# Moving the upper half of the expert token gather from ScalarE to VectorE, with the ScalarE expert loop rolled and the VectorE one unrolled

A Trainium2 kernel in raw Bass, reviewed for correctness before it was run.

## The reference

~~~python
import math
import jax, jax.numpy as jnp
from jax import lax
import numpy as np
D_MODEL = 1024
BATCH = 1
SEQ = 128
DEPTH = 2
DEC_BATCH = 1
DEC_SEQ = 512
PAST_LEN = 128
GRID_W = 64
D_CONV = 512
CONV_WIDTH = 31
N_HEADS = 4
HEAD_DIM = 64
V_DIM = 2 * HEAD_DIM
D_QK = N_HEADS * 2 * HEAD_DIM
D_ATTN = N_HEADS * V_DIM
D_MIX = D_CONV + D_ATTN
D_IN = 2 * D_CONV + 2 * D_QK + D_ATTN
N_EXPERTS = 16
EC_FACTOR = 2
D_EXPERT = 1024
ROPE_BASE = 10000.0
ROPE_AXIS = HEAD_DIM // 2
EPS = 1e-6
Q_BLOCK = 128
kernel_name = "hymba_conformer_diffattn_ec_dit_step"
def rms_norm(x, g):
    x32 = x.astype(jnp.float32)
    y = x32 * lax.rsqrt(jnp.mean(x32 * x32, axis=-1, keepdims=True) + EPS)
    return y.astype(x.dtype) * g
def modulation(cvec, w_mod, b_mod):
    m = jax.nn.silu(cvec) @ w_mod + b_mod
    return jnp.split(m, 6, axis=-1)
def axial_rope_tables(T):
    rows = T // GRID_W
    row = jnp.repeat(jnp.arange(rows, dtype=jnp.float32), GRID_W)
    col = jnp.tile(jnp.arange(GRID_W, dtype=jnp.float32), rows)
    inv = ROPE_BASE ** (-jnp.arange(0, ROPE_AXIS, 2, dtype=jnp.float32) / ROPE_AXIS)
    ar = row[:, None] * inv
    ac = col[:, None] * inv
    shp = (1, T, 1, 1, ROPE_AXIS // 2)
    return (jnp.cos(ar).reshape(shp), jnp.sin(ar).reshape(shp),
            jnp.cos(ac).reshape(shp), jnp.sin(ac).reshape(shp))
def rotate_half_pairs(x, cos, sin):
    n = x.shape[-1] // 2
    x1, x2 = x[..., :n], x[..., n:]
    cos = cos.astype(x.dtype)
    sin = sin.astype(x.dtype)
    return jnp.concatenate([x1 * cos - x2 * sin, x2 * cos + x1 * sin], axis=-1)
def apply_axial_rope(x, rope):
    cos_r, sin_r, cos_c, sin_c = rope
    return jnp.concatenate([rotate_half_pairs(x[..., :ROPE_AXIS], cos_r, sin_r),
                            rotate_half_pairs(x[..., ROPE_AXIS:], cos_c, sin_c)], axis=-1)
def diff_attention(q, k, v, lam):
    B, S = q.shape[0], q.shape[1]
    nb = S // Q_BLOCK
    qb = q.reshape(B, nb, Q_BLOCK, N_HEADS, 2, HEAD_DIM).transpose(1, 0, 2, 3, 4, 5)
    scale = HEAD_DIM ** -0.5
    def one_block(qi):
        s = jnp.einsum('bqhcd,bkhcd->bchqk', qi, k).astype(jnp.float32) * scale
        p = jax.nn.softmax(s, axis=-1)
        a = p[:, 0] - lam * p[:, 1]
        return jnp.einsum('bhqk,bkhv->bqhv', a.astype(v.dtype), v)
    o = lax.map(one_block, qb)
    return o.transpose(1, 0, 2, 3, 4).reshape(B, S, N_HEADS, V_DIM)
def conv_module(a, g, conv_w, conv_b, ln_g, ln_b):
    u = a * jax.nn.sigmoid(g)
    u = lax.conv_general_dilated(
        u, conv_w[:, None, :].astype(u.dtype), window_strides=(1,),
        padding=[(CONV_WIDTH // 2, CONV_WIDTH // 2)],
        dimension_numbers=('NWC', 'WIO', 'NWC'), feature_group_count=D_CONV) + conv_b
    u32 = u.astype(jnp.float32)
    mu = jnp.mean(u32, axis=-1, keepdims=True)
    var = jnp.mean((u32 - mu) ** 2, axis=-1, keepdims=True)
    un = ((u32 - mu) * lax.rsqrt(var + EPS)).astype(u.dtype) * ln_g + ln_b
    return jax.nn.silu(un)
def expert_choice(h, w_router, w_gate, w_up, w_down):
    B, T, D = h.shape
    C = EC_FACTOR * T // N_EXPERTS
    aff = jax.nn.softmax(jnp.einsum('btd,de->bte', h, w_router).astype(jnp.float32), axis=-1)
    gsel, idx = lax.top_k(aff.transpose(0, 2, 1), C)
    xs = jax.vmap(lambda hb, ib: hb[ib])(h, idx)
    hid = jax.nn.silu(jnp.einsum('becd,edf->becf', xs, w_gate)) * jnp.einsum('becd,edf->becf', xs, w_up)
    ye = jnp.einsum('becf,efd->becd', hid, w_down) * gsel[..., None].astype(h.dtype)
    return jax.vmap(lambda yb, ib: jnp.zeros((T, D), yb.dtype).at[ib.reshape(-1)].add(yb.reshape(-1, D)))(ye, idx)
def trunk_layer(x, cvec, layer_idx, rope, ctx_k, ctx_v, norm1_g, w_mod, b_mod, w_in, conv_w, conv_b,
                conv_ln_g, conv_ln_b, lambda_q1, lambda_k1, lambda_q2, lambda_k2, subln_g, w_out,
                norm2_g, w_router, w_gate, w_up, w_down):
    B, T, _ = x.shape
    sh1, sc1, g1, sh2, sc2, g2 = modulation(cvec, w_mod, b_mod)
    h = rms_norm(x, norm1_g) * (1 + sc1) + sh1
    z = h @ w_in
    conv_a, conv_g, q, k, v = jnp.split(
        z, [D_CONV, 2 * D_CONV, 2 * D_CONV + D_QK, 2 * D_CONV + 2 * D_QK], axis=-1)
    q = q.reshape(B, T, N_HEADS, 2, HEAD_DIM)
    k = k.reshape(B, T, N_HEADS, 2, HEAD_DIM)
    v = v.reshape(B, T, N_HEADS, V_DIM)
    if rope is None:
        keys, vals = k, v
    else:
        q = apply_axial_rope(q, rope)
        keys = jnp.concatenate([apply_axial_rope(k, rope), ctx_k.astype(k.dtype)], axis=1)
        vals = jnp.concatenate([v, ctx_v.astype(v.dtype)], axis=1)
    lam_init = 0.8 - 0.6 * math.exp(-0.3 * layer_idx)
    lam = (jnp.exp(jnp.sum(lambda_q1.astype(jnp.float32) * lambda_k1.astype(jnp.float32)))
           - jnp.exp(jnp.sum(lambda_q2.astype(jnp.float32) * lambda_k2.astype(jnp.float32))) + lam_init)
    o = diff_attention(q, keys, vals, lam)
    o = rms_norm(o, subln_g) * (1.0 - lam_init)
    mix = jnp.concatenate([conv_module(conv_a, conv_g, conv_w, conv_b, conv_ln_g, conv_ln_b),
                           o.reshape(B, T, D_ATTN)], axis=-1)
    x = x + g1 * (mix @ w_out)
    h2 = rms_norm(x, norm2_g) * (1 + sc2) + sh2
    x = x + g2 * expert_choice(h2, w_router, w_gate, w_up, w_down)
    return x, k, v
def setup_inputs(seed: int = 0) -> dict:
    key = jax.random.key(seed)
    ks = jax.random.split(key, 32)
    def nrm(k, shape, scale):
        return jax.random.normal(k, shape, jnp.float32) * scale
    gain = lambda k, shape: 1.0 + nrm(k, shape, 0.01)
    return {
        "x_prompt": nrm(ks[0], (BATCH, SEQ, D_MODEL), 1.0),
        "x_sample": nrm(ks[1], (DEC_BATCH, DEC_SEQ, D_MODEL), 1.0),
        "c": nrm(ks[2], (DEC_BATCH, D_MODEL), 1.0),
        "cache_k": nrm(ks[3], (DEC_BATCH, DEPTH, PAST_LEN, N_HEADS, 2, HEAD_DIM), 1.0),
        "cache_v": nrm(ks[4], (DEC_BATCH, DEPTH, PAST_LEN, N_HEADS, V_DIM), 1.0),
        "c_ctx": nrm(ks[5], (D_MODEL,), 1.0),
        "norm1_g": gain(ks[6], (DEPTH, D_MODEL)),
        "w_mod": nrm(ks[7], (DEPTH, D_MODEL, 6 * D_MODEL), 0.5 * D_MODEL ** -0.5),
        "b_mod": nrm(ks[8], (DEPTH, 6 * D_MODEL), 0.02),
        "w_in": nrm(ks[9], (DEPTH, D_MODEL, D_IN), D_MODEL ** -0.5),
        "conv_w": nrm(ks[10], (DEPTH, CONV_WIDTH, D_CONV), CONV_WIDTH ** -0.5),
        "conv_b": nrm(ks[11], (DEPTH, D_CONV), 0.02),
        "conv_ln_g": gain(ks[12], (DEPTH, D_CONV)),
        "conv_ln_b": nrm(ks[13], (DEPTH, D_CONV), 0.02),
        "lambda_q1": nrm(ks[14], (DEPTH, HEAD_DIM), 0.1),
        "lambda_k1": nrm(ks[15], (DEPTH, HEAD_DIM), 0.1),
        "lambda_q2": nrm(ks[16], (DEPTH, HEAD_DIM), 0.1),
        "lambda_k2": nrm(ks[17], (DEPTH, HEAD_DIM), 0.1),
        "subln_g": gain(ks[18], (DEPTH, V_DIM)),
        "w_out": nrm(ks[19], (DEPTH, D_MIX, D_MODEL), D_MIX ** -0.5),
        "norm2_g": gain(ks[20], (DEPTH, D_MODEL)),
        "w_router": nrm(ks[21], (DEPTH, D_MODEL, N_EXPERTS), D_MODEL ** -0.5),
        "w_gate": nrm(ks[22], (DEPTH, N_EXPERTS, D_MODEL, D_EXPERT), D_MODEL ** -0.5),
        "w_up": nrm(ks[23], (DEPTH, N_EXPERTS, D_MODEL, D_EXPERT), D_MODEL ** -0.5),
        "w_down": nrm(ks[24], (DEPTH, N_EXPERTS, D_EXPERT, D_MODEL), D_EXPERT ** -0.5),
        "final_norm_g": gain(ks[25], (D_MODEL,)),
    }
def reference(x_prompt, x_sample, c, cache_k, cache_v, c_ctx, norm1_g, w_mod, b_mod, w_in, conv_w,
              conv_b, conv_ln_g, conv_ln_b, lambda_q1, lambda_k1, lambda_q2, lambda_k2, subln_g,
              w_out, norm2_g, w_router, w_gate, w_up, w_down, final_norm_g):
    rope = axial_rope_tables(x_sample.shape[1])
    c_ctx_vec = c_ctx[None, None, :]
    c_lat = c[:, None, :]
    xp, xs = x_prompt, x_sample
    new_k, new_v = [], []
    for l in range(DEPTH):
        w = (norm1_g[l], w_mod[l], b_mod[l], w_in[l], conv_w[l], conv_b[l], conv_ln_g[l], conv_ln_b[l],
             lambda_q1[l], lambda_k1[l], lambda_q2[l], lambda_k2[l], subln_g[l], w_out[l], norm2_g[l],
             w_router[l], w_gate[l], w_up[l], w_down[l])
        xp, kp, vp = trunk_layer(xp, c_ctx_vec, l, None, None, None, *w)
        new_k.append(kp)
        new_v.append(vp)
        xs, _, _ = trunk_layer(xs, c_lat, l, rope, cache_k[:, l], cache_v[:, l], *w)
    y_prompt = rms_norm(xp, final_norm_g)
    y_sample = rms_norm(xs, final_norm_g)
    new_cache_k = jnp.stack(new_k, axis=1)
    new_cache_v = jnp.stack(new_v, axis=1)
    return (y_prompt, y_sample, new_cache_k, new_cache_v)
_drawn_inputs = setup_inputs
def setup_inputs(seed=0):
    import zlib
    import numpy as np
    out = dict(_drawn_inputs(seed))
    spreads = {}
    factors = {'norm1_g': 5.74,
     'conv_b': 6.766,
     'conv_ln_g': 8.0,
     'conv_ln_b': 8.0,
     'lambda_k2': 2.717,
     'subln_g': 8.0,
     'norm2_g': 6.4,
     'final_norm_g': 5.554}
    for name, (base, spread) in spreads.items():
        noise = np.random.default_rng([zlib.crc32(name.encode()), seed]).standard_normal(out[name].shape)
        drawn = base * np.exp(spread * noise) if base else spread * noise
        out[name] = __import__('jax').numpy.asarray(drawn.astype(out[name].dtype))
    for name, factor in factors.items():
        out[name] = (out[name] * factor).astype(out[name].dtype)
    return out
~~~

## The kernel before

This version passed the check below.

Parts that the change does not touch are left out, as marked.

~~~python
import math
from contextlib import ExitStack
import numpy as np
import concourse.bass as bass
from concourse import mybir
D = 1024
DEPTH = 2
N_CTX, N_LAT, PAST = 128, 512, 128
N_TOK = N_CTX + N_LAT
H, HD = 4, 64
VD = 2 * HD
D_CONV, TAPS = 512, 31
GRID_W = 64
ROPE_BASE, ROPE_AXIS = 10000.0, HD // 2
EXPERTS, D_EXP = 16, 1024
CAP_CTX, CAP_LAT = 2 * N_CTX // EXPERTS, 2 * N_LAT // EXPERTS
CAP = CAP_LAT + CAP_CTX
EPS = 1e-6
P = 128
KD = D // P
TILES = N_TOK // P
CH = D_CONV // P
HALO = TAPS // 2
U_LEN = HALO + N_CTX + HALO + N_LAT + HALO
C_LEN = N_CTX + HALO + N_LAT
LAT0 = N_CTX + HALO
BANK = 512
UNIT = KD * BANK
SLOTS = 6
MAP_STEP = BANK + 3 * P
MOD_ORDER = (0, 1, 2, 3, 4, 5, 10, 11, 6, 7, 8, 9)
MOD_FIRST = 4
BLK = BANK // P
HALF = P // 2
STRIP = P // 4
PROJ_ORDER = (0, 1, 3, 2, 4)
BLOCKS = 4 * BLK + TILES
BLOCK_LIST = ((0, 0), (1, 0), (0, 1), (1, 1), (0, 2), (0, 3), (1, 2), (1, 3)) + tuple(
    (i, b) for i in (2, 3) for b in range(BLK))
PROJ_SLOTS = ((0, 1), (2, 3))
MOD_SLOTS = ((2, 3), (1, 0))
UNIT_SLOTS = ((2, 3, 4, 5, 1, 0), (1, 0, 4, 5, 3, 2))
OUT_SLOTS = ((1, 0), (3, 2))
MOD_LIST = ([(0, m) for m in MOD_ORDER] + [(1, m) for m in MOD_ORDER[:MOD_FIRST]],
            [(1, m) for m in MOD_ORDER[MOD_FIRST:]])
MOD_EARLY = (MOD_FIRST, 0)
MOD_BLOCK = 8
MOD_GROUP = 4
MOD_COLS = 2 * MOD_GROUP
ATT = TILES * H
OUT_TILES = (1, 2, 3, 4, 0)
TOP_ROUNDS = CAP // 8
PICK_SPLIT = 40
PICK_LOAD = 8
# ... lines 55 to 60 left out
def build(nc, x_prompt, x_sample, c, cache_k, cache_v, c_ctx, norm1_g, w_mod, b_mod, w_in, conv_w, conv_b,
# ... lines 62 to 65 left out
    ALU, ACT = mybir.AluOpType, mybir.ActivationFunctionType
    AX = mybir.AxisListType.X
    lam_init = [0.8 - 0.6 * math.exp(-0.3 * l) for l in range(DEPTH)]
    ctx = ExitStack()
    with ctx:
        def sb(name, shape, dt=f32):
            return ctx.enter_context(nc.sbuf_tensor(name, shape, dt))
        def signal(name, per_layer=0, unit=1):
            return Signal(ctx.enter_context(nc.semaphore(name)), per_layer, unit)
        x_res = nc.dram_tensor("x_res", (N_TOK, D), f32, kind="Internal").ap()
        picks = nc.dram_tensor("picks", (EXPERTS, CAP), u32, kind="Internal").ap()
# ... lines 77 to 157 left out
        ps = ctx.enter_context(nc.psum_tensor("ps", [P, 8, BANK], f32))
# ... lines 159 to 268 left out
        def tokens(t):
            return slice(t * P, (t + 1) * P)
        def picks_of(engine, e, at, n):
            src = top_i[0:1, at:at + n] if e == 0 else pick_row[:, e * CAP + at:e * CAP + at + n]
            return nc.values_load_multi_w_load_instructions(
                src, engines=[engine], min_val=0, max_val=(N_LAT if at < CAP_LAT else N_CTX) - 1,
                skip_runtime_bounds_check_because="max_index counts within the row that it searched")[1]
        def picked_row(j, pick):
            rows = mix[:, :, N_CTX:N_TOK] if j < CAP_LAT else mix[:, :, 0:N_CTX]
            return rows[:, :, bass.ds(pick, 1)]
# ... lines 279 to 294 left out
        def _(sp):
# ... lines 296 to 317 left out
            for l in range(DEPTH):
# ... lines 319 to 351 left out
                for i in range(6):
# ... lines 353 to 362 left out
                    expert_unit(l, 0, i)
                sp.wait_ge(*top_round.at(l, TOP_ROUNDS))
                sp.dma_start(picks, top_i).then_inc(picks_stored.sem, 16)
                sp.wait_ge(*picks_stored.at(l, 1))
                sp.dma_start(pick_row, picks.rearrange("(a e) n -> a (e n)", a=1)).then_inc(picks_loaded.sem, 16)
                with sp.Fori(1, EXPERTS) as e:
                    for i in range(6):
# ... lines 370 to 377 left out
        def _(pe):
# ... lines 379 to 432 left out
            for l in range(DEPTH):
# ... lines 434 to 658 left out
                def gate_up(e, b):
                    pe.wait_ge(*picked_lo_ready.at(l, e + 1))
                    pe.wait_ge(*picked_hi_ready.at(l, e + 1))
                    for i in range(4):
                        pe.wait_ge(*expert_loaded[i].at(l, e + 1))
                        w = ring[:, UNIT_SLOTS[l][i], :].rearrange("p (k n) -> p k n", k=KD // 2)
                        for f in range(KD):
                            for kk in range(KD // 2):
                                k = (i // 2) * (KD // 2) + kk
                                for c in range(2):
                                    o = f * P + c * HALF
                                    last = nc.tensor.matmul(
                                        ps[c * HALF:(c + 1) * HALF, 2 * (i % 2) + f // BLK,
                                           f % BLK * CAP:(f % BLK + 1) * CAP],
                                        w[:, kk, o:o + HALF], picked_t[:, b, k, :],
                                        start=(k == 0 and f % BLK == 0), stop=(k == KD - 1 and f % BLK == BLK - 1))
                        last.then_inc(expert_used.sem, 1)
                def down(e):
                    for half in range(2):
# ... lines 678 to 680 left out
                        for d in range(KD):
                            for kk in range(KD // 2):
                                k = half * (KD // 2) + kk
                                for c in range(2):
                                    o = d * P + c * HALF
                                    last = nc.tensor.matmul(
                                        ps[c * HALF:(c + 1) * HALF, 4 + d // BLK, d % BLK * CAP:(d % BLK + 1) * CAP],
                                        w[:, kk, o:o + HALF], hid[:, k, :],
                                        start=(k == 0 and d % BLK == 0), stop=(k == KD - 1 and d % BLK == BLK - 1))
                            if half == 1 and d == BLK - 1:
                                last.then_inc(result_lo_done.sem, 1)
                        last.then_inc(expert_used.sem, 1)
                def result_transposes(e):
# ... lines 694 to 697 left out
                    last.then_inc(result_back.sem, 1)
                with nc.Fori(0, EXPERTS // 2, engines=[mybir.EngineType.PE], hint_back_edge=True) as pair:
                    for b in range(2):
                        gate_up(2 * pair + b, b)
# ... lines 702 to 705 left out
        def _(act):
# ... lines 707 to 717 left out
            def copy_mod_rows(l, group):
                act.wait_ge(*mod_rows_done.at(l, (group + 1) * MOD_GROUP))
                if l + group > 0:
                    act.wait_ge(*mod_cols_done.at(l, group))
                nc.scalar.activation(mod_rows, ps[:, 6, :], ACT.Copy).then_inc(mod_rows_copied.sem, 1)
            def block_mod_rows(l, n):
                u = mod_at(l, n)
                if u is not None and u % MOD_GROUP == MOD_GROUP - 1:
                    copy_mod_rows(l, u // MOD_GROUP)
            for l in range(DEPTH):
# ... lines 728 to 742 left out
                if MOD_EARLY[l]:
                    for t in range(TILES):
                        square_tile(t)
                    for t in range(TILES):
                        act.wait_ge(*x_transposed.at(l, t + 1))
                        nc.scalar.activation(mix[:, 4:KD, tokens(t)],
                                             ps[:, 2 * (t % 3) + 1, :].rearrange("p (k n) -> p k n", k=4), ACT.Copy)\
                          .then_inc(h_hi_ready.sem, 1)
                    copy_mod_rows(l, 0)
# ... lines 752 to 758 left out
                else:
                    for t in range(3):
                        square_tile(t)
                    for t in range(TILES):
                        h_hi(t)
                        if t + 3 < TILES:
                            square_tile(t + 3)
                for n, (i, b) in enumerate(BLOCK_LIST):
                    lat, con = ps[:, 2 * (n % 3), :], ps[:, 2 * (n % 3) + 1, 0:N_CTX]
                    act.wait_ge(*proj_done.at(l, n + 1))
                    if i == 0:
                        if b == 0:
                            act.wait_ge(*halo_zero.at(l, 1))
                        nc.scalar.activation(u[:, b, HALO + LAT0:HALO + LAT0 + N_LAT], lat, ACT.Copy)
                        last = nc.scalar.activation(u[:, b, HALO:HALO + N_CTX], con, ACT.Copy)
                    elif i == 1:
                        if b >= 2:
                            act.wait_ge(*glu_ready.at(l, b - 1))
                        nc.scalar.activation(conv_tmp[:, b % 2, LAT0:C_LEN], lat, ACT.Sigmoid)
                        last = nc.scalar.activation(conv_tmp[:, b % 2, 0:N_CTX], con, ACT.Sigmoid)
                    else:
                        dst, scale = (k_t, 1.0) if i == 2 else (q_t, HD ** -0.5)
                        nc.scalar.activation(dst[:, b, N_CTX:N_TOK], lat, ACT.Copy, scale=scale)
                        last = nc.scalar.activation(dst[:, b, 0:N_CTX], con, ACT.Copy, scale=scale)
                    last.then_inc(proj_copied.sem, 1)
                    block_mod_rows(l, n)
# ... lines 785 to 799 left out
                for t in range(TILES):
                    n = 4 * BLK + t
                    act.wait_ge(*proj_done.at(l, n + 1))
                    nc.scalar.activation(v_tok[:, t, :], ps[:, 2 * (n % 3), :], ACT.Copy).then_inc(proj_copied.sem, 1)
                    block_mod_rows(l, n)
                    if t == 2 and l == 0:
                        act.wait_ge(*lam_summed.at(0, 1))
                        nc.scalar.activation(lam_e[:], lam_e[:], ACT.Exp).then_inc(lam_exped.sem, 1)
# ... lines 808 to 812 left out
                act.wait_ge(*glu_ready.at(l, CH))
                nc.scalar.activation(key_rows, ps[:, 6, :], ACT.Copy).then_inc(keys_copied.sem, 1)
                def store_cache():
                    act.wait_ge(*proj_copied.at(l, 4 * BLK + 1))
# ... lines 817 to 837 left out
                def mix_o(t):
                    act.wait_ge(*o_transposed.at(l, t + 1))
                    nc.scalar.activation(mix[:, CH:KD, tokens(t)], ps[:, 6, :].rearrange("p (h n) -> p h n", h=H),
                                         ACT.Copy, scale=sub_cols[:, l:l + 1]).then_inc(o_mixed.sem, 1)
                exps(0)
                exps(1)
                store_cache()
                for s in range(ATT):
                    n = N_TOK if s >= H else N_CTX
                    if s > H and s % H == 3:
                        mix_o(s // H - 1)
                    act.wait_ge(*a_transposed.at(l, s + 1))
                    if s > 0:
                        act.wait_ge(*pv_done.at(l, s))
                    nc.scalar.activation(a_col[:, 0:n], ps[:, 6:8, :].rearrange("p b n -> p (b n)")[:, 0:n], ACT.Copy)\
                      .then_inc(a_col_ready.sem, 1)
                    if s + 2 < ATT:
                        exps(s + 2)
                conv_out()
                act.wait_ge(*gates_transposed.at(l, 1))
                for v in range(2):
                    for n in range(2):
                        last = nc.scalar.activation(gate1[:, v, n * BANK:(n + 1) * BANK], ps[:, 2 + 2 * v + n, :],
                                                    ACT.Copy)
                last.then_inc(gates_ready.sem, 1)
                mix_o(TILES - 1)
                act.wait_ge(*gates_transposed.at(l, 2))
                for n in range(2):
                    last = nc.scalar.activation(gate2[:, n * BANK:(n + 1) * BANK], ps[0:CAP, 4 + n, :], ACT.Copy)
                last.then_inc(gates_ready.sem, 1)
                def unit_rows(i):
                    act.wait_ge(*x2_ready.at(l, i + 1))
                    if i > 0:
                        act.wait_ge(*x2_transposed.at(l, i))
                    nc.scalar.activation(x_norm[:], x_tile[:, i % 2, :], ACT.Square,
                                         accum_out=ssq[:, TILES:TILES + 1]).then_inc(ssq2_ready.sem, 1)
                    act.wait_ge(*rstd2_ready.at(l, i + 1))
                    nc.scalar.activation(x_norm[:], x_tile[:, i % 2, :], ACT.Copy, scale=rstd[:, TILES:TILES + 1])\
                      .then_inc(unit_row_ready.sem, 1)
                def h2_hi(i):
                    v = vec(OUT_TILES[i])
                    act.wait_ge(*x2_transposed.at(l, i + 1))
                    for k in range(4, KD):
                        last = nc.scalar.activation(mix[:, k, tokens(OUT_TILES[i])], ps[:, 5, tokens(k - 4)], ACT.Identity,
                                                    scale=scale2[:, k, v:v + 1], bias=mod[:, l, 3 * KD + k, v:v + 1])
                    last.then_inc(h2_hi_ready.sem, 1)
                def router_exp(i):
                    act.wait_ge(*r_max_ready.at(l, i + 1))
                    nc.scalar.activation(r_exp[:], ps[:, 6, 0:EXPERTS], ACT.Exp, bias=r_max[:],
                                         accum_out=r_sum[:]).then_inc(r_exp_ready.sem, 1)
                unit_rows(0)
                h2_hi(0)
                for i in range(1, TILES - 1):
                    unit_rows(i)
                    router_exp(i - 1)
                    h2_hi(i)
                router_exp(TILES - 2)
                unit_rows(TILES - 1)
                h2_hi(TILES - 1)
                router_exp(TILES - 1)
                def pick_hi(e):
                    for at in range(PICK_SPLIT, CAP, PICK_LOAD):
                        if e == 0:
                            act.wait_ge(*top_round.at(l, at // 8 + 1))
                        elif e == 1 and at == PICK_SPLIT:
                            act.wait_ge(*picks_loaded.at(l, 1))
                        for j, pick in enumerate(picks_of(mybir.EngineType.Activation, e, at, PICK_LOAD), at):
                            last = nc.scalar.activation(picked_t[:, e % 2, :, j:j + 1], picked_row(j, pick), ACT.Copy)
                    last.then_inc(picked_hi_ready.sem, 1)
                pick_hi(0)
                for e in range(EXPERTS):
                    if e + 1 < EXPERTS:
                        pick_hi(e + 1)
                    for half in range(2):
                        act.wait_ge(*expert_used.at(l, e * 6 + 3))
                        nc.scalar.activation(silu_g[:, half, :].rearrange("p (f n) -> p f n", f=BLK),
                                             halves(half), ACT.Silu)\
                          .then_inc(silu_ready.sem, 1)
                    for half in range(2):
                        if half == 0:
                            act.wait_ge(*result_lo_done.at(l, e + 1))
                        else:
                            act.wait_ge(*expert_used.at(l, e * 6 + 6))
                        nc.scalar.activation(result_t[:, half * BLK:(half + 1) * BLK, :], halves(4 + half), ACT.Copy)\
                          .then_inc(result_copied.sem, 1)
            for t in range(TILES):
                act.wait_ge(*tile_loaded[t].at(DEPTH, 1))
                if t > 0:
                    act.wait_ge(*ssq_ready.at(DEPTH, t))
                nc.scalar.activation(x_tile[:, 1, :], x_all[:, t, :], ACT.Square, accum_out=ssq[:, t:t + 1])\
                  .then_inc(ssq_ready.sem, 1)
            act.wait_ge(*cache_stored.at(DEPTH - 1, 2))
        @block.vector
        def _(dve):
            steps = [0]
            def step(ins):
                ins.then_inc(dve_step.sem, 1)
                steps[0] += 1
                return steps[0]
            def own(n):
                dve.wait_ge(dve_step.sem, n)
            def setup_columns():
                dve.wait_ge(*consts_ready.at(0, 2))
                nc.vector.tensor_reduce(pair_sum[:], ident[:].rearrange("p (c n) -> p n c", c=4)[:, 0:MOD_COLS, :], AX, ALU.add)
                dve.wait_ge(*setup_transposed.at(0, 2))
                nc.vector.tensor_copy(conv_cols[:].rearrange("p l n -> p (l n)"), ps[:, 7, 0:DEPTH * TAPS * CH])
                nc.vector.tensor_copy(par_cols[:].rearrange("p l n -> p (l n)"),
                                      ps[:, 7, DEPTH * TAPS * CH:DEPTH * (TAPS * CH + C_ALL)])\
                  .then_inc(par_ready.sem, 1)
                dve.wait_ge(*par_ready.at(0, 1))
            def setup_lambda():
                dve.wait_ge(*misc_loaded.at(0, 4 * DEPTH + 3 * DEPTH + 2))
                own(step(nc.vector.tensor_tensor(lam_prod, lam_rows[:, :, 0:4:2, :], lam_rows[:, :, 1:4:2, :], ALU.mult)))
                nc.vector.tensor_reduce(lam_e[:], lam_prod, AX, ALU.add).then_inc(lam_summed.sem, 1)
            def setup_past():
                dve.wait_ge(*past_transposed.at(0, 1))
                for layer in range(DEPTH):
                    last = nc.vector.tensor_copy(past_k_t[:, layer].rearrange("p h n -> p (h n)"),
                                                 ps[:, 1 + 4 * layer, :])
                last.then_inc(past_copied.sem, 1)
            def setup_constants():
                dve.wait_ge(*lam_exped.at(0, 1))
                for l in range(DEPTH):
                    nc.vector.tensor_scalar(neg_lam[:, l:l + 1], lam_e[:, l, 1:2], lam_e[:, l, 0:1], -lam_init[l],
                                            ALU.subtract, ALU.add)
                    last = nc.vector.tensor_scalar(sub_cols[:, l:l + 1], par_cols[:, l, C_SUB:C_SUB + 1],
                                                   1.0 - lam_init[l], None, ALU.mult)
                last.then_inc(setup_copied.sem, 1)
            setup_columns()
            for l in range(DEPTH):
# ... lines 968 to 976 left out
                def gain(dst, layer, q, at):
                    g = par_cols[:, layer, at:at + KD].unsqueeze(2).to_broadcast([P, KD, 2])
                    return nc.vector.scalar_tensor_tensor(dst, mod[:, layer, q * KD:(q + 1) * KD, :], 1.0, g,
                                                          ALU.add, ALU.mult)
                def tile_mean_square(t):
                    dve.wait_ge(*ssq_ready.at(l, t + 1))
                    nc.vector.tensor_scalar(mean_sq[:, t:t + 1], ssq[:, t:t + 1], 1.0 / D, EPS,
                                            ALU.mult, ALU.add).then_inc(mean_sq_ready.sem, 1)
                def normalise(t):
                    dve.wait_ge(*rstd_ready.at(l, t + 1))
                    nc.vector.tensor_scalar(x_all[:, t, :], x_all[:, t, :], rstd[:, t:t + 1], None, ALU.mult)\
                      .then_inc(x_norm_ready.sem, 1)
                def h_lo(t):
                    dve.wait_ge(*x_transposed.at(l, t + 1))
                    v = vec(t)
                    for k in range(4):
                        last = nc.vector.tensor_scalar(mix[:, k, tokens(t)], ps[:, 2 * (t % 3), tokens(k)],
                                                       scale1[:, l, k, v:v + 1], mod[:, l, k, v:v + 1],
                                                       ALU.mult, ALU.add)
                    last.then_inc(h_lo_ready.sem, 1)
                if l > 0:
                    dve.wait_ge(*mod1_ready.at(l, 1))
                tile_mean_square(0)
                for t in range(TILES):
                    if t + 1 < TILES:
                        tile_mean_square(t + 1)
                    normalise(t)
                    if l > 0 and t > 0:
                        h_lo(t - 1)
                if l == 0:
# ... lines 1007 to 1016 left out
                    for k in range(4):
                        for v, cols in ((0, slice(0, N_CTX)), (1, slice(N_CTX, N_TOK))):
                            nc.vector.tensor_scalar(mix[:, k, cols], mix[:, k, cols], scale1[:, l, k, v:v + 1],
                                                    mod[:, l, k, v:v + 1], ALU.mult, ALU.add)\
                              .then_inc(k_lo_ready.sem, 1)
                else:
                    h_lo(TILES - 1)
                def glu(b):
                    dve.wait_ge(*proj_copied.at(l, block_no(1, b) + 1))
                    for ucol, col, n in ((HALO, 0, N_CTX), (HALO + LAT0, LAT0, N_LAT)):
                        dst = u[:, b, ucol:ucol + n]
                        last = nc.vector.tensor_tensor(dst, dst, conv_tmp[:, b % 2, col:col + n], ALU.mult)
                    last.then_inc(glu_ready.sem, 1)
                done = [0] * CH
                def taps(chunks, t0, t1):
                    for t in range(t0, t1):
                        for j in chunks:
                            w = conv_cols[:, l, t * CH + j:t * CH + j + 1]
                            src = u[:, j, t:t + C_LEN]
                            if t == 0:
                                dve.wait_ge(*glu_ready.at(l, j + 1))
                                ins = nc.vector.tensor_scalar(acc[:, j, :], src, w,
                                                              par_cols[:, l, C_CB + j:C_CB + j + 1],
                                                              ALU.mult, ALU.add)
                            else:
                                own(done[j])
                                ins = nc.vector.scalar_tensor_tensor(acc[:, j, :], src, w, acc[:, j, :],
                                                                     ALU.mult, ALU.add)
                            if t == TAPS - 1:
                                ins.then_inc(conv_ready.sem, 1)
                            else:
                                done[j] = step(ins)
                def rotate(i):
# ... lines 1050 to 1053 left out
                    own(step(last))
                    nc.vector.tensor_tensor(x, x, cos_sb[:].unsqueeze(1).to_broadcast([P, H, N_LAT]), ALU.mult)
                    own(step(nc.vector.tensor_tensor(rope_tmp, rope_tmp,
                                                     sin_sb[:].unsqueeze(1).to_broadcast([P, H, N_LAT]), ALU.mult)))
                    nc.vector.tensor_tensor(x, x, rope_tmp, ALU.add).then_inc(rope_ready.sem, 1)
                glu(0)
# ... lines 1060 to 1073 left out
                for j in range(CH):
                    for c0, c1, bank in ((LAT0, C_LEN, 1), (0, N_CTX, 3)):
                        last = nc.vector.scalar_tensor_tensor(acc[:, j, c0:c1], ps[:, bank, 0:c1 - c0], -1.0 / D_CONV,
                                                              acc[:, j, c0:c1], ALU.mult, ALU.add)
                    last.then_inc(centred.sem, 1)
                if l == 0:
# ... lines 1080 to 1084 left out
                for j in range(CH):
                    for c0, c1 in ((0, N_CTX), (LAT0, C_LEN)):
                        last = nc.vector.tensor_tensor(acc[:, j, c0:c1], acc[:, j, c0:c1], conv_rstd[:, c0:c1], ALU.mult)
                    last.then_inc(conv_normed.sem, 1)
                first, units = MOD_EARLY[l], len(MOD_LIST[l])
# ... lines 1090 to 1107 left out
                def o_norm(t):
                    b = t % 2
                    own(step(nc.vector.tensor_tensor(o_sq[:], o_tok[:, b], o_tok[:, b], ALU.mult)))
                    own(step(nc.vector.tensor_reduce(o_ss[:, b, :], o_sq[:], AX, ALU.add)))
                    nc.vector.tensor_scalar(o_ss[:, b, :], o_ss[:, b, :], 1.0 / VD, EPS, ALU.mult, ALU.add)\
                      .then_inc(o_mean_sq_ready.sem, 1)
                def o_scale(t):
                    b = t % 2
                    dve.wait_ge(*o_rstd_ready.at(l, t + 1))
                    nc.vector.tensor_tensor(o_tok[:, b], o_tok[:, b],
                                            o_rstd[:, b, :].unsqueeze(2).to_broadcast([P, H, VD]), ALU.mult)\
                      .then_inc(o_normed.sem, 1)
                def take_o(s):
                    dve.wait_ge(*pv_done.at(l, s + 1))
                    nc.vector.tensor_scalar(o_tok[:, (s // H) % 2, s % H, :], ps[:, 7, tokens(1)],
                                            row_r[:, s % 3, 0:1], None, ALU.mult)\
                      .then_inc(o_copied.sem, 1)
                    if s % H == H - 1:
# ... lines 1126 to 1129 left out
                for s in range(ATT):
# ... lines 1131 to 1134 left out
                    own(step(nc.vector.scalar_tensor_tensor(row_c[:, b:b + 1], row_sum[:, b, 0:1], neg_lam[:, l:l + 1],
                                                            row_r[:, s % 3, 1:2], ALU.mult, ALU.mult)))
                    nc.vector.scalar_tensor_tensor(a_row[:, b, 0:n], prob[:, b, 1, 0:n], row_c[:, b:b + 1],
                                                   prob[:, b, 0, 0:n], ALU.mult, ALU.add)\
                      .then_inc(a_ready.sem, 1)
                    if s + 2 < ATT:
                        row_max(s + 2)
                    if s > 0:
                        take_o(s - 1)
                    if s > H and s % H == 1:
                        o_scale(s // H - 1)
                    if s == H:
# ... lines 1147 to 1150 left out
                def x2(i):
# ... lines 1152 to 1155 left out
                    y = ps[:, 2 * b:2 * b + 2, :].rearrange("p b n -> p (b n)")
                    own(step(nc.vector.tensor_tensor(out_tmp, y, gate1[:, vec(OUT_TILES[i]), :], ALU.mult)))
                    dve.wait_ge(*x_loaded[b].at(l, i // 2 + 1))
                    nc.vector.tensor_tensor(x_tile[:, b, :], x_tile[:, b, :], out_tmp, ALU.add)\
                      .then_inc(x2_ready.sem, 1)
                def mean_square(i):
                    dve.wait_ge(*ssq2_ready.at(l, i + 1))
                    nc.vector.tensor_scalar(mean_sq[:, TILES:TILES + 1], ssq[:, TILES:TILES + 1], 1.0 / D, EPS,
                                            ALU.mult, ALU.add).then_inc(mean_sq2_ready.sem, 1)
                def h2_lo(i):
                    dve.wait_ge(*x2_transposed.at(l, i + 1))
                    v = vec(OUT_TILES[i])
                    for k in range(4):
                        last = nc.vector.tensor_scalar(mix[:, k, tokens(OUT_TILES[i])], ps[:, 4, tokens(k)], scale2[:, k, v:v + 1],
                                                       mod[:, l, 3 * KD + k, v:v + 1], ALU.mult, ALU.add)
                    last.then_inc(h2_lo_ready.sem, 1)
                def router_max(i):
# ... lines 1173 to 1175 left out
                def affinity(i):
                    dve.wait_ge(*r_exp_ready.at(l, i + 1))
                    own(step(nc.vector.reciprocal(r_sum[:], r_sum[:])))
                    nc.vector.tensor_scalar(aff[:], r_exp[:], r_sum[:], None, ALU.mult).then_inc(aff_ready.sem, 1)
                def take_aff(i):
                    dve.wait_ge(*aff_transposed.at(l, i + 1))
# ... lines 1182 to 1184 left out
                def top_rounds(cols, at, rounds, n):
                    left = aff_t[:, cols]
                    for r in rounds:
                        i = at + 8 * r
                        own(step(nc.vector.max(top_v[:, i:i + 8], left)))
                        nc.vector.max_index(top_i[:, i:i + 8], top_v[:, i:i + 8], left).then_inc(top_round.sem, 1)
                        if r + 1 == n:
                            dve.wait_ge(*top_round.at(l, i // 8 + 1))
                        else:
                            own(step(nc.vector.match_replace(left, top_v[:, i:i + 8], left, -1.0)))
# ... lines 1195 to 1197 left out
                x2(0)
                mean_square(0)
                x2(1)
                for i in range(last):
                    h2_lo(i)
                    if i + 1 < last:
                        mean_square(i + 1)
                    if i + 2 < last:
                        x2(i + 2)
                    if i > 0:
                        take_aff(i - 1)
                    router_max(i)
                    affinity(i)
                take_aff(last - 1)
                top_latent(0, 1)
                x2(last)
                top_latent(1, 2)
                mean_square(last)
                top_latent(2, 3)
                h2_lo(last)
                top_latent(3, 5)
                router_max(last)
                top_latent(5, 6)
                affinity(last)
                top_latent(6, CAP_LAT // 8)
                take_aff(last)
                top_rounds(slice(0, N_CTX), CAP_LAT, range(CAP_CTX // 8), CAP_CTX // 8)
                own(step(nc.vector.tensor_copy(top_f, top_i)))
                nc.vector.tensor_scalar_add(top_f[:, 0:CAP_LAT], top_f[:, 0:CAP_LAT], float(N_CTX))\
                  .then_inc(top_ready.sem, 1)
                dve.wait_ge(*top_transposed.at(l, 1))
                nc.vector.tensor_copy(row_idx[:], ps[0:CAP, 4, 0:EXPERTS])
                nc.vector.tensor_copy(gsel[:], ps[0:CAP, 5, 0:EXPERTS]).then_inc(result_taken.sem, 1)
                dve.wait_ge(*result_taken.at(l, 1))
                def gated_hidden(e):
                    for half in range(2):
                        dve.wait_ge(*expert_used.at(l, e * 6 + 4))
                        dve.wait_ge(*silu_ready.at(l, e * 2 + half + 1))
                        nc.vector.tensor_tensor(hid[:, half * BLK:(half + 1) * BLK, :],
                                                silu_g[:, half, :].rearrange("p (f n) -> p f n", f=BLK),
                                                halves(2 + half), ALU.mult).then_inc(hid_ready.sem, 1)
                def gated_result(e):
                    dve.wait_ge(*result_back.at(l, e + 1))
                    dve.wait_ge(*residual_written[0].at(l, e + 3))
                    nc.vector.scalar_tensor_tensor(added, ps[0:CAP, 6:8, :].rearrange("p b n -> p (b n)"),
                                                   gsel[:, bass.ds(e, 1)], gate2[:], ALU.mult, ALU.mult)\
                      .then_inc(result_taken.sem, 1)
                with dve.Fori(0, EXPERTS) as e:
                    gated_hidden(e)
                    gated_result(e)
            def last_mean_square(t):
                dve.wait_ge(*ssq_ready.at(DEPTH, t + 1))
                nc.vector.tensor_scalar(mean_sq[:, t:t + 1], ssq[:, t:t + 1], 1.0 / D, EPS, ALU.mult, ALU.add)\
                  .then_inc(mean_sq_ready.sem, 1)
            dve.wait_ge(*gain_loaded.at(0, 1))
            last_mean_square(0)
            for t in range(TILES):
                if t + 1 < TILES:
                    last_mean_square(t + 1)
                dve.wait_ge(*rstd_ready.at(DEPTH, t + 1))
                nc.vector.scalar_tensor_tensor(x_all[:, t, :], x_all[:, t, :], rstd[:, t:t + 1], x_norm[:],
                                               ALU.mult, ALU.mult).then_inc(y_ready.sem, 1)
        @block.gpsimd
        def _(pool):
            steps = [0]
            def step(ins):
                ins.then_inc(pool_step.sem, 1)
                steps[0] += 1
                return steps[0]
            def own(n):
                pool.wait_ge(pool_step.sem, n)
            def inv_sqrt(dst, src, ready):
                nc.gpsimd.tensor_tensor(dst, src, neg_half[:, 0:src.shape[1]], ALU.pow).then_inc(ready.sem, 1)
            nc.gpsimd.memset(eps[:], EPS)
            nc.gpsimd.memset(neg_half[:], -0.5)
            own(step(nc.gpsimd.memset(ident[:], 0.0)))
            nc.gpsimd.affine_select(out=ident[:], in_=ident[:], compare_op=ALU.not_equal, fill=1.0, base=0,
                                    pattern=[[-1, P]], channel_multiplier=1).then_inc(consts_ready.sem, 1)
            nc.gpsimd.memset(cond_silu[:], 0.0)
            nc.gpsimd.memset(ones[:], 1.0).then_inc(consts_ready.sem, 1)
            def load_x(dst, l, t, loaded):
                src = input_rows(t) if l == 0 else x_res[tokens(t), :]
                pool.dma_start(dst, src).then_inc(loaded.sem, 16)
            def load_misc():
                for l in range(DEPTH):
                    for f, src in enumerate((lambda_q1, lambda_k1, lambda_q2, lambda_k2)):
                        pool.dma_start(lam_rows[:, l, f, :], src[l:l + 1, :].to_broadcast([P, HD]))\
                            .then_inc(misc_loaded.sem, 16)
                    pool.dma_start(past_k[:, l, :], cache_k[0, l].rearrange("t h c d -> t (h c d)"))\
                        .then_inc(misc_loaded.sem, 16)
                    pool.dma_start(past_v[:, l, :], cache_v[0, l].rearrange("t h d -> t (h d)"))\
                        .then_inc(misc_loaded.sem, 16)
                    pool.dma_start(router[:, l], w_router[l].rearrange("(k p) e -> p k e", p=P))\
# ... lines 1291 to 1293 left out
            for l in range(DEPTH):
# ... lines 1295 to 1325 left out
                def pick_lo(e):
                    for at in range(0, PICK_SPLIT, PICK_LOAD):
                        if e == 0:
                            pool.wait_ge(*top_round.at(l, at // 8 + 1))
                        elif e == 1 and at == 0:
                            pool.wait_ge(*picks_loaded.at(l, 1))
                        for j, pick in enumerate(picks_of(mybir.EngineType.Pool, e, at, PICK_LOAD), at):
                            last = nc.gpsimd.tensor_copy(picked_t[:, e % 2, :, j:j + 1], picked_row(j, pick))
                    last.then_inc(picked_lo_ready.sem, 1)
                pool.wait_ge(*h2_lo_ready.at(l, TILES))
# ... lines 1336 to 1343 left out
                for e in range(EXPERTS):
                    pool.wait_ge(*residual_written[0].at(l, 3 + e))
                    pool.wait_ge(*result_taken.at(l, e + 2))
                    nc.gpsimd.indirect_dma_start(
                        out=x_res, out_offset=bass.IndirectOffsetOnAxis(ap=row_idx[:, e:e + 1], axis=0),
                        in_=added, in_offset=None, compute_op=ALU.add)\
                      .then_inc(residual_written[0].sem, 16)
# ... lines 1351 to 1358 left out
_INS = ['x_prompt', 'x_sample', 'c', 'cache_k', 'cache_v', 'c_ctx', 'norm1_g', 'w_mod', 'b_mod', 'w_in', 'conv_w',
        'conv_b', 'conv_ln_g', 'conv_ln_b', 'lambda_q1', 'lambda_k1', 'lambda_q2', 'lambda_k2', 'subln_g', 'w_out',
        'norm2_g', 'w_router', 'w_gate', 'w_up', 'w_down', 'final_norm_g']
_OUTS = [((1, N_CTX, D), 'float32'), ((1, N_LAT, D), 'float32'), ((1, DEPTH, N_CTX, H, 2, HD), 'float32'),
# ... lines 1363 to 1371 left out
def kernel(**inputs):
    import numpy as _np
    import concourse.bacc as _bacc
    from concourse import mybir as _mybir
    from concourse.bass_utils import run_bass_kernel_spmd as _run
    nc = _bacc.Bacc("TRN2", target_bir_lowering=False, num_devices=1)
    given = {name: _np.ascontiguousarray(inputs[name]) for name in _INS}
    given["rope_cos"], given["rope_sin"] = rope_constants()
    arrays, args = {}, []
    for name, a in given.items():
        arrays[f"in_{name}_dram"] = a
        args.append(nc.dram_tensor(f"in_{name}_dram", a.shape, _mybir.dt.from_np(a.dtype), kind="ExternalInput").ap())
    for i, (shape, dtype) in enumerate(_OUTS):
        dt = _mybir.dt.from_np(_np.dtype(dtype))
        args.append(nc.dram_tensor(f"out_{i}_dram", shape, dt, kind="ExternalOutput").ap())
# ... lines 1387 to 1390 left out
~~~

## The change

For each expert, columns 40 to 79 of `picked_t` were gathered by ScalarE. The change leaves only expert 0's columns on ScalarE and gives those of experts 1 to 15 to VectorE, one expert ahead of use. ScalarE's expert body no longer needs values known when the kernel is built, so it becomes a hardware loop. VectorE's loop is unrolled because `picked_t[:, e % 2, ...]` and the pick addresses need a constant `e`.

~~~diff
--- before.py
+++ after.py
@@ -894,21 +894,14 @@
                 router_exp(TILES - 2)
                 unit_rows(TILES - 1)
                 h2_hi(TILES - 1)
                 router_exp(TILES - 1)
-                def pick_hi(e):
-                    for at in range(PICK_SPLIT, CAP, PICK_LOAD):
-                        if e == 0:
-                            act.wait_ge(*top_round.at(l, at // 8 + 1))
-                        elif e == 1 and at == PICK_SPLIT:
-                            act.wait_ge(*picks_loaded.at(l, 1))
-                        for j, pick in enumerate(picks_of(mybir.EngineType.Activation, e, at, PICK_LOAD), at):
-                            last = nc.scalar.activation(picked_t[:, e % 2, :, j:j + 1], picked_row(j, pick), ACT.Copy)
-                    last.then_inc(picked_hi_ready.sem, 1)
-                pick_hi(0)
-                for e in range(EXPERTS):
-                    if e + 1 < EXPERTS:
-                        pick_hi(e + 1)
+                for at in range(PICK_SPLIT, CAP, PICK_LOAD):
+                    act.wait_ge(*top_round.at(l, at // 8 + 1))
+                    for j, pick in enumerate(picks_of(mybir.EngineType.Activation, 0, at, PICK_LOAD), at):
+                        last = nc.scalar.activation(picked_t[:, 0, :, j:j + 1], picked_row(j, pick), ACT.Copy)
+                last.then_inc(picked_hi_ready.sem, 1)
+                with act.Fori(0, EXPERTS) as e:
                     for half in range(2):
                         act.wait_ge(*expert_used.at(l, e * 6 + 3))
                         nc.scalar.activation(silu_g[:, half, :].rearrange("p (f n) -> p f n", f=BLK),
                                              halves(half), ACT.Silu)\
@@ -1239,11 +1232,21 @@
                 def gated_result(e):
                     dve.wait_ge(*result_back.at(l, e + 1))
                     dve.wait_ge(*residual_written[0].at(l, e + 3))
                     nc.vector.scalar_tensor_tensor(added, ps[0:CAP, 6:8, :].rearrange("p b n -> p (b n)"),
-                                                   gsel[:, bass.ds(e, 1)], gate2[:], ALU.mult, ALU.mult)\
+                                                   gsel[:, e:e + 1], gate2[:], ALU.mult, ALU.mult)\
                       .then_inc(result_taken.sem, 1)
-                with dve.Fori(0, EXPERTS) as e:
+                def pick_hi(e):
+                    if e == 1:
+                        dve.wait_ge(*picks_loaded.at(l, 1))
+                        dve.wait_ge(*picked_hi_ready.at(l, 1))
+                    for at in range(PICK_SPLIT, CAP, PICK_LOAD):
+                        for j, pick in enumerate(picks_of(mybir.EngineType.DVE, e, at, PICK_LOAD), at):
+                            last = nc.vector.tensor_copy(picked_t[:, e % 2, :, j:j + 1], picked_row(j, pick))
+                    last.then_inc(picked_hi_ready.sem, 1)
+                for e in range(EXPERTS):
+                    if e + 1 < EXPERTS:
+                        pick_hi(e + 1)
                     gated_hidden(e)
                     gated_result(e)
             def last_mean_square(t):
                 dve.wait_ge(*ssq_ready.at(DEPTH, t + 1))
~~~

## The check

The check is the build for the chip, then a run in the instruction-level simulator with its race detector on. The run must end, and the outputs must be finite and agree with the reference within bounds. The ways it can end:

A. it passes
B. a data race: two accesses to the same memory (SBUF, PSUM or DRAM) that nothing orders, a PSUM bank conflict among them
C. a semaphore race: a wait that different increments can meet, or an increment or clear that is not ordered with a wait and can change what the wait sees
D. deadlock or hang: instructions wait on each other for ever, whether the build finds the cycle, the simulator stops, or the run times out
E. NaN or inf turns up in an output or on the way
F. wrong values: finite, but they differ from the reference by more than the check allows
G. a read of memory that was never written or still holds another tile's data, or an access out of bounds
H. the build refuses the kernel: no space, an operand or instruction that the hardware rules do not allow, or a check of the builder such as low-precision accumulation
I. the chip stops the program with an error

## The review, before the run

**`picked_t` reuse.** This is the first risk, because the buffer has two halves and a new writer. VectorE's `pick_hi(e + 1)` writes half `(e + 1) % 2`, which `gate_up(e - 1)` read last.
- VectorE has by then run `gated_result(e - 1)`, which waits `result_back.at(l, e)`. PE raises that after gate, up, down and transposes of expert e-1, so the half is free.
- For `pick_hi(1)` in layer 1, the last reader is `gate_up(15)` of layer 0. `gated_result(15)` covers it.
- ScalarE's expert 0 write in layer 1 follows `expert_used` 96 of layer 0, which is after `gate_up(14)`.
- GpSimd still writes columns 0 to 39 and VectorE writes 40 to 79, so they are disjoint.

**`mix` as a source.** VectorE now reads all eight chunks, and ScalarE's `h2_hi` wrote chunks 4 to 7. `dve.wait_ge(*picked_hi_ready.at(l, 1))` follows ScalarE's expert 0 gather, which follows every `h2_hi`. Chunks 0 to 3 are VectorE's own and were synchronised through the router round trip. In layer 1, `h_hi` overwrites `mix` only after ScalarE has seen `expert_used` 96. PE reaches that only after waiting for the sixteenth `picked_hi_ready`, so VectorE's last gather is finished.

**`picked_hi_ready` with two incrementers.** This is the place that deserves the least trust.
- Per layer there is one increment from ScalarE and fifteen from VectorE (`pick_hi(1)` to `pick_hi(15)`), 16 in all. PE waits for `e + 1`, which is 1 to 16.
- VectorE waits for count 1 of the layer before its own first increment, so counts 1 and 2 cannot swap.
- In layer 1, ScalarE's increment is number 17. It comes after ScalarE's `expert_used` 96 wait, hence after VectorE's number 16 was consumed by PE.
- Each count therefore has exactly one possible source.

**`pick_row` and `top_i`.** VectorE's register loads start after `picks_loaded.at(l, 1)`. The layer 1 DMA into `pick_row` waits for layer 1 `top_round` counts, which VectorE raises after all its layer 0 loads. ScalarE's expert 0 reads of `top_i` keep their wait, `top_round.at(l, at // 8 + 1)`. ScalarE no longer waits for `picks_loaded` directly, but from expert 0's result copies on it stays behind it through PE and VectorE.

**Deadlock.** VectorE now blocks on `picks_loaded` before `gated_hidden(0)`. SP's visible work before that DMA is the six unit loads of expert 0, the `top_round` wait, the store of `top_i` into `picks` and the `picks_stored` wait. The ring slots involved are freed by earlier PE and ScalarE work, not by `gated_hidden(0)`. The elided SP lines are an unseen part. `pick_hi(e + 1)` needs nothing from PE beyond expert e-1, and `gated_hidden(e)` needs `pick_hi(e)`, issued one trip earlier.

**Rolled ScalarE loop.** The waits become `e * 6 + 3`, `e + 1` and `e * 6 + 6` with a loop register. VectorE's old loop used the same forms and PE's uses them on `pair`. No address in the body depends on `e`. Silu and Copy alternate, and Copy is filler in every table set, as the Trainium skill's "ScalarE: Activation LUTs" page states. A reload per trip costs time only.

**Other buffers and PSUM.**
- `silu_g`, `hid`, `result_t` and `added` keep their former waits and order.
- The gather touches no PSUM. Banks 0 to 7 keep the same producers and waits.

**Shapes, dtypes, builder.**
- CAP is 80. The `at` values 40, 48, 56, 64, 72 cover 40 to 79, and 64 is a clean boundary between latent and context rows.
- `nc.vector.tensor_copy` has the operands GpSimd's `pick_lo` already uses, so dtype and dynamic slice are acceptable.
- Register loads come eight at a time, as ScalarE did over 16 experts.
- `gsel[:, e:e + 1]` is now a constant slice of the same column.
- `last` inside `pick_hi` is local and does not disturb the outer integer.

**Numerics.** A copy is a copy on either engine.

Chances: A 88, B 3, C 3, D 2, E 0.5, F 1, G 0.5, H 1.5, I 0.5.

Forecast: A

## The result

The version passed the check. It also gave the right result on a Trainium2 chip.

## An earlier try

An earlier version of this change failed with a semaphore race:

~~~text
SemaphoreRace: DVE (I-6841) increments semaphore 206:picked_hi_ready from 1 to 2 and is not ordered after PE (I-1510)'s wait for it >= 1, which can be met by Activation (I-4987) (incremented it to 1) and also by this update: on hardware the wait may pass after either.
~~~

From that version to this one:

~~~diff
--- before.py
+++ after.py
@@ -1232,18 +1232,19 @@
                 def gated_result(e):
                     dve.wait_ge(*result_back.at(l, e + 1))
                     dve.wait_ge(*residual_written[0].at(l, e + 3))
                     nc.vector.scalar_tensor_tensor(added, ps[0:CAP, 6:8, :].rearrange("p b n -> p (b n)"),
                                                    gsel[:, e:e + 1], gate2[:], ALU.mult, ALU.mult)\
                       .then_inc(result_taken.sem, 1)
                 def pick_hi(e):
                     if e == 1:
                         dve.wait_ge(*picks_loaded.at(l, 1))
+                        dve.wait_ge(*picked_hi_ready.at(l, 1))
                     for at in range(PICK_SPLIT, CAP, PICK_LOAD):
                         for j, pick in enumerate(picks_of(mybir.EngineType.DVE, e, at, PICK_LOAD), at):
                             last = nc.vector.tensor_copy(picked_t[:, e % 2, :, j:j + 1], picked_row(j, pick))
                     last.then_inc(picked_hi_ready.sem, 1)
                 for e in range(EXPERTS):
                     if e + 1 < EXPERTS:
                         pick_hi(e + 1)
                     gated_hidden(e)
                     gated_result(e)
~~~

## Which parts matter

Each of these was run through the same check:

- the change without its part at lines 898 to 910 (from `def pick_hi(e):`) of the kernel before: failed with a data race ("RaceCondition: Single-core race (core 0) / WRITE(v_sb) without proper synchronization with prior op WRITE(v_sb) which is Activation instruction #237, but this WRITE is only synchronized with Activation instructions through #236. / Prior Instruction I-5012 : ACT Activation out=[dt.float32@v_sb_set+680:[[2560, 128], [80, 8]]] in=[dt.float32@mix_set:R[Activation_tmp_5010][[5120, 128], [640, 8]], 0, 1, 0] func=ActivationFunctionType.Copy ")
- the change without its part at lines 1243 to 1245 (from `gsel[:, bass.ds(e, 1)], gate2[:], ALU.mult, ALU.mult)\`) of the kernel before: deadlocked ("DeadlockException: Deadlock detected! / simulate(): machine quiescent with 7 timeline(s) still parked — deadlock: /   core 0 I-1925: parked on SemWait { wait: SyncWait { sync_type: semaphore, id: 206, ant_name: Some("picked_hi_ready"), wait_mode: sem_ge_reg, wait_value: None, wait_reg: Some("PE_tmp_1920") }, receive_overhead_ns: 12 }")

## Why

**Two engines on one semaphore.** `picked_hi_ready` now gets one increment per layer from ScalarE (expert 0) and fifteen from VectorE (`pick_hi(1)` to `pick_hi(15)`). PE waits for `picked_hi_ready.at(l, e + 1)`, so 16 increments meet 16 waits. What keeps the sum meaningful is the line `dve.wait_ge(*picked_hi_ready.at(l, 1))` under `if e == 1`.

The earlier try lacked exactly that line and failed. The checker found that VectorE "increments semaphore 206:picked_hi_ready from 1 to 2 and is not ordered after PE (I-1510)'s wait for it >= 1, which can be met by Activation (I-4987)". Without the line, the only wait inside VectorE's `pick_hi(1)` was for `picks_loaded`, and ScalarE's expert 0 copies are not part of that chain. VectorE's increment could then release `gate_up(0)` while columns 40 to 79 of expert 0 were still being written. With the line, VectorE's first increment always comes second, so a count of 1 can only mean ScalarE's gather.

At the layer boundary, ScalarE's increment 17 follows its last wait of layer 0, `expert_used.at(l, e * 6 + 6)` with e = 15. PE raises that after passing its wait for 16.

**One writer per column.** Running without the part that strips ScalarE's gather left both engines gathering experts 1 to 15, and it ended in a data race. The prior write is at `v_sb_set+680`. With 8 × 80 = 640 elements per half, 680 is half 1, column 40, which fits ScalarE's first copy for expert 1. The new write was "only synchronized with Activation instructions through #236" while the clash is with #237. That fits VectorE's wait covering ScalarE's expert 0 gather and nothing later. Removing ScalarE's later gathers is therefore necessary.

**The increments must still come from somewhere.** Running without the part that unrolls VectorE's loop and adds `pick_hi` deadlocked. The waiter is PE at `pe.wait_ge(*picked_hi_ready.at(l, e + 1))` in `gate_up`; the tool names semaphore 206 with a register-held value. ScalarE's only increment of the layer comes before its expert loop. The next would have come from VectorE's `last.then_inc(picked_hi_ready.sem, 1)`, which that version lacks. By count PE stops at a wait for 2; the register's value is not printed.

**Reuse of the two halves.** `pick_hi(e + 1)` overwrites the half that `gate_up(e - 1)` read. Before it, VectorE has run `gated_result(e - 1)`, whose `dve.wait_ge(*result_back.at(l, e + 1))` is then a wait for the end of expert e-1. Issuing the gather two experts ahead would break this; not run.

**The memory under `picked_t`.** The race message shows that it lies in `v_sb`, whose row of 2560 elements equals 5 × 512, the size of `v_tok`. If the two share storage, the first gather must also follow attention's reads. `dve.wait_ge(*pv_done.at(l, s + 1))` in `take_o` gives that in VectorE's program order for each call made; the printed loop reaches `take_o(ATT - 2)`, and the last call is not printed. The allocation lines are not printed either.

**`mix` as a source.** VectorE's `affinity` waits for `r_exp_ready`. ScalarE's last `router_exp` follows its last `h2_hi`, so chunks 4 to 7 are complete before any VectorE gather, even apart from the new wait. No run isolates this in layer 1.

**Not settled.** The runs do not test the rolled ScalarE loop separately, the layer 1 reuse of `pick_row`, or the removal of the `picks_loaded` wait alone. Those rest on reading and on the whole version passing.

## On a chip

The version also gave the right result on a Trainium2 chip, so the DMA, register-load and dynamic-slice paths worked there at least once. A correct chip run would not by itself have proved the semaphore hand-over, since the earlier try's tool message says that on hardware the wait "may pass after either"; that ordering rests on the code and the race checker. Port contention between VectorE's copies and GpSimd's (the Trainium skill, "SBUF — State Buffer") concerns time, and nothing shown measures it.

## The review in hindsight

The forecast of A was right, and the step that decided it was the count on `picked_hi_ready`: "VectorE waits for count 1 of the layer before its own first increment, so counts 1 and 2 cannot swap." The earlier try failed for want of exactly that wait, and the review had named this semaphore as the place to trust least. Its layer boundary argument, with number 17 behind PE's use of number 16, also holds.

One small point: the review leaned on the same wait to order VectorE's reads of `mix` chunks 4 to 7. By reading, `affinity(last)` already waits for a `router_exp` that follows every `h2_hi`, so the wait's real work is the semaphore count. The review treated `picked_t` as a buffer of its own. The later tool message shows that it lies in `v_sb`, and the allocation is among the lines left out.

## What to carry to other kernels

When part of a loop's work moves to another engine but keeps its semaphore, list every incrementer and ask which one can supply each count. If two engines feed one counter and a wait is meant to single out one engine's increment, check that the other engine's later increments are ordered after that one, in every round and in both directions, even where the data they cover is already ordered. Check both ends of such a move as well: work left on the old engine can race with the new writer, and work dropped without a replacement can leave the consumer parked on a count that never comes.
